# Per-block pipelining of the closing add, final norm and output store, with clean-up of unused names in the encoder kernel

A Trainium2 kernel in raw Bass, reviewed for correctness before it was run.

## The reference

~~~python
import math
import jax, jax.numpy as jnp
from jax import lax
import numpy as np
D_MODEL = 2048
BATCH = 1
SEQ = 256
DEPTH = 1
MEM_LEN = 256
RWKV_HEADS = 16
RWKV_HEAD_DIM = 64
RWKV_WIDTH = RWKV_HEADS * RWKV_HEAD_DIM
ATT_Q_HEADS = 16
ATT_KV_HEADS = 4
ATT_HEAD_DIM = 64
ATT_WIDTH = ATT_Q_HEADS * ATT_HEAD_DIM
ATT_KV_WIDTH = ATT_KV_HEADS * ATT_HEAD_DIM
MIX_WIDTH = RWKV_WIDTH + ATT_WIDTH
WINDOW = 128
BLOCK = 128
DECAY_RANK = 96
ICLR_RANK = 96
VRES_RANK = 64
GATE_RANK = 256
GN_EPS = 64e-5
RWKV_COLS = 3 * RWKV_WIDTH + 2 * DECAY_RANK + 2 * ICLR_RANK + GATE_RANK
IN_COLS = RWKV_COLS + ATT_WIDTH + 2 * ATT_KV_WIDTH
N_BUCKETS = 32
MAX_DISTANCE = 128
XATT_HEADS = 4
XATT_HEAD_DIM = 128
XATT_WIDTH = XATT_HEADS * XATT_HEAD_DIM
N_GROUPS = 4
EXPERTS_PER_GROUP = 8
TOP_K = 2
D_EXPERT = 512
EPS = 1e-6
NEG_INF = -1e30
kernel_name = "hymba_rwkv7_swa_hmoe_encoder"
def _split(x, sizes):
    idx, acc = [], 0
    for s in sizes[:-1]:
        acc += s
        idx.append(acc)
    return jnp.split(x, idx, axis=-1)
def rms_norm(x, g):
    xf = x.astype(jnp.float32)
    y = xf * lax.rsqrt(jnp.mean(xf * xf, axis=-1, keepdims=True) + EPS)
    return (y * g.astype(jnp.float32)).astype(x.dtype)
def centred_shift(u, mu_prev, mu_next):
    prev = jnp.pad(u, ((0, 0), (1, 0), (0, 0)))[:, :-1]
    nxt = jnp.pad(u, ((0, 0), (0, 1), (0, 0)))[:, 1:]
    return u + mu_prev * (prev - u) + mu_next * (nxt - u)
def _rwkv7_step(S, inp):
    r, w, k, v, a, b = inp
    Sa = jnp.einsum('zbhvk,zbhk->zbhv', S, a)
    S = S * w[..., None, :] + Sa[..., :, None] * b[..., None, :] + v[..., :, None] * k[..., None, :]
    return S, jnp.einsum('zbhvk,zbhk->zbhv', S, r)
def rwkv7_bidirectional(u, v_first, decay_w0, decay_w2, iclr_a0, iclr_a2, gate_w2, vres,
                        k_k, k_a, r_k, ln_g, ln_b):
    B, T, _ = u.shape
    C, H, N = RWKV_WIDTH, RWKV_HEADS, RWKV_HEAD_DIM
    f32 = jnp.float32
    r, k, v, wd, ad, gd = _split(u, (C, C, C, 2 * DECAY_RANK, 2 * ICLR_RANK, GATE_RANK))
    wd = wd.reshape(B, T, 2, DECAY_RANK)
    ad = ad.reshape(B, T, 2, ICLR_RANK)
    w_pre = (decay_w0 + jnp.einsum('btzr,zrc->btzc', jnp.tanh(wd), decay_w2)).astype(f32)
    decay = jnp.exp(-jnp.exp(-jax.nn.softplus(-w_pre) - 0.5))
    a = jax.nn.sigmoid((iclr_a0 + jnp.einsum('btzr,zrc->btzc', ad, iclr_a2)).astype(f32))
    g = jax.nn.sigmoid(gd) @ gate_w2
    if vres is None:
        v_first = v
    else:
        v0, v1, v2 = vres
        v = v + (v_first - v) * jax.nn.sigmoid(v0 + (v @ v1) @ v2)
    kk = (k * k_k).astype(f32).reshape(B, T, H, N)
    kk = kk / jnp.maximum(jnp.sqrt(jnp.sum(kk * kk, axis=-1, keepdims=True)), 1e-12)
    kd = k.astype(f32)[:, :, None, :] * (1.0 + (a - 1.0) * k_a.astype(f32))
    def per_dir(t):
        t = t.reshape(B, T, 2, H, N)
        t = jnp.stack([t[:, :, 0], jnp.flip(t[:, :, 1], axis=1)])
        return jnp.moveaxis(t, 2, 0)
    def shared(t):
        t = t.astype(f32).reshape(B, T, H, N)
        return jnp.moveaxis(jnp.stack([t, jnp.flip(t, axis=1)]), 2, 0)
    kk_s = shared(kk)
    xs = (shared(r), per_dir(decay), per_dir(kd), shared(v), -kk_s, kk_s * per_dir(a))
    S0 = jnp.zeros((2, B, H, N, N), f32)
    _, ys = lax.scan(_rwkv7_step, S0, xs)
    y = jnp.moveaxis(ys[:, 0] + jnp.flip(ys[:, 1], axis=0), 0, 1)
    mu = jnp.mean(y, axis=-1, keepdims=True)
    var = jnp.mean((y - mu) ** 2, axis=-1, keepdims=True)
    yn = ((y - mu) * lax.rsqrt(var + GN_EPS)).reshape(B, T, C) * ln_g + ln_b
    rh = r.astype(f32).reshape(B, T, H, N)
    kb = (kd[:, :, 0] + kd[:, :, 1]).reshape(B, T, H, N)
    bonus = jnp.sum(rh * kb * r_k.astype(f32).reshape(H, N), axis=-1, keepdims=True) * v.astype(f32).reshape(B, T, H, N)
    out = (yn + bonus.reshape(B, T, C)) * g
    return out.astype(u.dtype), v_first
def t5_bucket(rel):
    nb = N_BUCKETS // 2
    max_exact = nb // 2
    ret = jnp.where(rel > 0, nb, 0)
    n = jnp.abs(rel)
    large = max_exact + (jnp.log(jnp.maximum(n, max_exact).astype(jnp.float32) / max_exact)
                         / math.log(MAX_DISTANCE / max_exact) * (nb - max_exact)).astype(jnp.int32)
    large = jnp.minimum(large, nb - 1)
    return ret + jnp.where(n < max_exact, n, large)
def window_attention(q, k, v, sink, rel_bias_table):
    B, T = q.shape[:2]
    nb = T // BLOCK
    G = ATT_Q_HEADS // ATT_KV_HEADS
    f32 = jnp.float32
    qb = q.astype(f32).reshape(B, nb, BLOCK, ATT_KV_HEADS, G, ATT_HEAD_DIM)
    def band(t):
        tp = jnp.pad(t.astype(f32), ((0, 0), (BLOCK, BLOCK), (0, 0), (0, 0)))
        return jnp.concatenate([tp[:, o:o + T].reshape(B, nb, BLOCK, ATT_KV_HEADS, ATT_HEAD_DIM)
                                for o in (0, BLOCK, 2 * BLOCK)], axis=2)
    kb, vb = band(k), band(v)
    s = jnp.einsum('bnikgd,bnjkd->bnkgij', qb, kb) * (ATT_HEAD_DIM ** -0.5)
    i = jnp.arange(BLOCK)[:, None]
    j = jnp.arange(3 * BLOCK)[None, :]
    rel = j - BLOCK - i
    bias = rel_bias_table[t5_bucket(rel)].astype(f32)
    bias = jnp.transpose(bias, (2, 0, 1)).reshape(ATT_KV_HEADS, G, BLOCK, 3 * BLOCK)
    key_pos = jnp.arange(nb)[:, None, None] * BLOCK - BLOCK + j[None]
    mask = (jnp.abs(rel)[None] <= WINDOW) & (key_pos >= 0) & (key_pos < T)
    s = jnp.where(mask[None, :, None, None], s + bias, NEG_INF)
    sk = sink.astype(f32).reshape(ATT_KV_HEADS, G, 1)
    m = jnp.maximum(jnp.max(s, axis=-1), sk)
    p = jnp.exp(s - m[..., None])
    denom = jnp.sum(p, axis=-1) + jnp.exp(sk - m)
    o = jnp.einsum('bnkgij,bnjkd->bnikgd', p, vb)
    o = o / jnp.transpose(denom, (0, 1, 4, 2, 3))[..., None]
    return o.reshape(B, T, ATT_WIDTH).astype(q.dtype)
def memory_cross_attention(h, mem_n, wq, wk, wv, wo):
    B, T, _ = h.shape
    M = mem_n.shape[1]
    q = (h @ wq).reshape(B, T, XATT_HEADS, XATT_HEAD_DIM).astype(jnp.float32)
    k = (mem_n @ wk).reshape(B, M, XATT_HEADS, XATT_HEAD_DIM).astype(jnp.float32)
    v = (mem_n @ wv).reshape(B, M, XATT_HEADS, XATT_HEAD_DIM)
    s = jnp.einsum('bthd,bmhd->bhtm', q, k) * (XATT_HEAD_DIM ** -0.5)
    p = jax.nn.softmax(s, axis=-1).astype(v.dtype)
    o = jnp.einsum('bhtm,bmhd->bthd', p, v).reshape(B, T, XATT_WIDTH)
    return o @ wo
def hierarchical_moe(h, w_coarse, b_coarse, w_fine, b_fine, w_gate, w_up, w_down):
    B, T, D = h.shape
    xf = h.reshape(B * T, D)
    cl = (xf @ w_coarse).astype(jnp.float32) + b_coarse
    cp = jax.nn.softmax(cl, axis=-1)
    p_g, g_idx = lax.top_k(cp, 1)
    g_oh = jax.nn.one_hot(g_idx[:, 0], N_GROUPS, dtype=jnp.float32)
    fl = (xf @ w_fine).astype(jnp.float32).reshape(-1, N_GROUPS, EXPERTS_PER_GROUP) + b_fine
    fl_sel = jnp.sum(fl * g_oh[:, :, None], axis=1)
    top_v, top_i = lax.top_k(fl_sel, TOP_K)
    top_w = jax.nn.softmax(top_v, axis=-1) * p_g
    fine_gate = jnp.sum(jax.nn.one_hot(top_i, EXPERTS_PER_GROUP, dtype=jnp.float32) * top_w[..., None], axis=1)
    gate = g_oh[:, :, None] * fine_gate[:, None, :]
    y = jnp.zeros_like(xf)
    for grp in range(N_GROUPS):
        hg = jax.nn.silu(jnp.einsum('nd,edf->nef', xf, w_gate[grp])) * jnp.einsum('nd,edf->nef', xf, w_up[grp])
        hg = hg * gate[:, grp, :, None].astype(hg.dtype)
        y = y + jnp.einsum('nef,efd->nd', hg, w_down[grp])
    return y.reshape(B, T, D)
def setup_inputs(seed: int = 0) -> dict:
    key = jax.random.key(seed)
    ks = iter(jax.random.split(key, 48))
    f32 = jnp.float32
    def nrm(shape, scale):
        return scale * jax.random.normal(next(ks), shape, f32)
    def unif(shape, lo, hi):
        return jax.random.uniform(next(ks), shape, f32, lo, hi)
    C, L = RWKV_WIDTH, DEPTH
    return {
        "x": nrm((BATCH, SEQ, D_MODEL), 1.0),
        "mem": nrm((BATCH, MEM_LEN, D_MODEL), 1.0),
        "w_in": nrm((L, D_MODEL, IN_COLS), D_MODEL ** -0.5),
        "shift_prev": unif((L, RWKV_COLS), 0.0, 0.5),
        "shift_next": unif((L, RWKV_COLS), 0.0, 0.5),
        "decay_w0": unif((L, 2, C), -4.0, 1.0),
        "decay_w2": nrm((L, 2, DECAY_RANK, C), 0.5 * DECAY_RANK ** -0.5),
        "iclr_a0": nrm((L, 2, C), 0.5),
        "iclr_a2": nrm((L, 2, ICLR_RANK, C), 0.5 * ICLR_RANK ** -0.5),
        "gate_w2": nrm((L, GATE_RANK, C), GATE_RANK ** -0.5),
        "vres_v0": nrm((L - 1, C), 0.5),
        "vres_w1": nrm((L - 1, C, VRES_RANK), C ** -0.5),
        "vres_w2": nrm((L - 1, VRES_RANK, C), 0.5 * VRES_RANK ** -0.5),
        "k_k": 0.85 + nrm((L, C), 0.1),
        "k_a": 1.0 + nrm((L, C), 0.1),
        "r_k": nrm((L, C), 0.1),
        "ln_x_gain": 1.0 + nrm((L, C), 0.1),
        "ln_x_bias": nrm((L, C), 0.02),
        "att_sink": nrm((L, ATT_Q_HEADS), 1.0),
        "att_out_gain": 1.0 + nrm((L, ATT_WIDTH), 0.1),
        "rel_bias_table": nrm((N_BUCKETS, ATT_Q_HEADS), 0.5),
        "w_out": nrm((L, MIX_WIDTH, D_MODEL), MIX_WIDTH ** -0.5),
        "norm_mix": 1.0 + nrm((L, D_MODEL), 0.05),
        "norm_xatt": 1.0 + nrm((L, D_MODEL), 0.05),
        "mem_norm": 1.0 + nrm((L, D_MODEL), 0.05),
        "xatt_wq": nrm((L, D_MODEL, XATT_WIDTH), D_MODEL ** -0.5),
        "xatt_wk": nrm((L, D_MODEL, XATT_WIDTH), D_MODEL ** -0.5),
        "xatt_wv": nrm((L, D_MODEL, XATT_WIDTH), D_MODEL ** -0.5),
        "xatt_wo": nrm((L, XATT_WIDTH, D_MODEL), XATT_WIDTH ** -0.5),
        "norm_moe": 1.0 + nrm((L, D_MODEL), 0.05),
        "router_coarse_w": nrm((L, D_MODEL, N_GROUPS), D_MODEL ** -0.5),
        "router_coarse_b": nrm((L, N_GROUPS), 0.01),
        "router_fine_w": nrm((L, D_MODEL, N_GROUPS * EXPERTS_PER_GROUP), D_MODEL ** -0.5),
        "router_fine_b": nrm((L, N_GROUPS, EXPERTS_PER_GROUP), 0.01),
        "expert_w_gate": nrm((L, N_GROUPS, EXPERTS_PER_GROUP, D_MODEL, D_EXPERT), D_MODEL ** -0.5),
        "expert_w_up": nrm((L, N_GROUPS, EXPERTS_PER_GROUP, D_MODEL, D_EXPERT), D_MODEL ** -0.5),
        "expert_w_down": nrm((L, N_GROUPS, EXPERTS_PER_GROUP, D_EXPERT, D_MODEL), D_EXPERT ** -0.5),
        "final_norm": 1.0 + nrm((D_MODEL,), 0.05),
    }
def reference(x, mem, w_in, shift_prev, shift_next, decay_w0, decay_w2, iclr_a0, iclr_a2, gate_w2,
              vres_v0, vres_w1, vres_w2, k_k, k_a, r_k, ln_x_gain, ln_x_bias, att_sink, att_out_gain,
              rel_bias_table, w_out, norm_mix, norm_xatt, mem_norm, xatt_wq, xatt_wk, xatt_wv, xatt_wo,
              norm_moe, router_coarse_w, router_coarse_b, router_fine_w, router_fine_b,
              expert_w_gate, expert_w_up, expert_w_down, final_norm):
    B, T, _ = x.shape
    h = x
    v_first = None
    for l in range(DEPTH):
        hn = rms_norm(h, norm_mix[l])
        proj = hn @ w_in[l]
        u_r, q, k, v = _split(proj, (RWKV_COLS, ATT_WIDTH, ATT_KV_WIDTH, ATT_KV_WIDTH))
        u_r = centred_shift(u_r, shift_prev[l], shift_next[l])
        vres = None if l == 0 else (vres_v0[l - 1], vres_w1[l - 1], vres_w2[l - 1])
        y_r, v_first = rwkv7_bidirectional(u_r, v_first, decay_w0[l], decay_w2[l], iclr_a0[l], iclr_a2[l],
                                           gate_w2[l], vres, k_k[l], k_a[l], r_k[l], ln_x_gain[l], ln_x_bias[l])
        y_a = window_attention(q.reshape(B, T, ATT_Q_HEADS, ATT_HEAD_DIM),
                               k.reshape(B, T, ATT_KV_HEADS, ATT_HEAD_DIM),
                               v.reshape(B, T, ATT_KV_HEADS, ATT_HEAD_DIM),
                               att_sink[l], rel_bias_table)
        y_a = rms_norm(y_a, att_out_gain[l])
        h = h + jnp.concatenate([y_r, y_a], axis=-1) @ w_out[l]
        hn = rms_norm(h, norm_xatt[l])
        mem_n = rms_norm(mem, mem_norm[l])
        h = h + memory_cross_attention(hn, mem_n, xatt_wq[l], xatt_wk[l], xatt_wv[l], xatt_wo[l])
        hn = rms_norm(h, norm_moe[l])
        h = h + hierarchical_moe(hn, router_coarse_w[l], router_coarse_b[l], router_fine_w[l], router_fine_b[l],
                                 expert_w_gate[l], expert_w_up[l], expert_w_down[l])
    return rms_norm(h, final_norm)
_drawn_inputs = setup_inputs
def setup_inputs(seed=0):
    import zlib
    import numpy as np
    out = dict(_drawn_inputs(seed))
    spreads = {}
    factors = {'decay_w2': 3.734,
     'ln_x_bias': 3.565,
     'att_sink': 4.889,
     'norm_xatt': 8.0,
     'mem_norm': 6.33,
     'router_coarse_b': 24.576,
     'router_fine_b': 55.554,
     'norm_moe': 7.739}
    for name, (base, spread) in spreads.items():
        noise = np.random.default_rng([zlib.crc32(name.encode()), seed]).standard_normal(out[name].shape)
        drawn = base * np.exp(spread * noise) if base else spread * noise
        out[name] = __import__('jax').numpy.asarray(drawn.astype(out[name].dtype))
    for name, factor in factors.items():
        out[name] = (out[name] * factor).astype(out[name].dtype)
    return out
~~~

## The kernel before

This version passed the check below.

Parts that the change does not touch are left out, as marked.

~~~python
import math
from contextlib import ExitStack
import numpy as np
import concourse.bass as bass
from concourse import mybir
F32 = mybir.dt.float32
I32 = mybir.dt.int32
ALU = mybir.AluOpType
ACT = mybir.ActivationFunctionType
AX = mybir.AxisListType
ds = bass.ds
P = 128
D, T, TB = 2048, 256, 2
KD = D // P
C = 1024
CT = C // P
DR = 96
CH = 64
NCH = T // CH
AH = 16
BAND = 3 * P
XH, XD = 4, 128
NE, NG, EPG, F = 32, 4, 8, 512
NR = NG + NE
EPS, GN_EPS = 1e-6, 64e-5
C0 = math.exp(-0.5)
CAP = 64
BIG = 4096.0
SLOT = KD * F
ID, BO, MK, SU, ON, IO, SM, TV, DI, HB = 0, 128, 256, 768, 896, 1024, 1088, 1344, 1348, 1356
NCST = 1357
P_MIX, P_XATT, P_MEM, P_SP, P_SN = 0, 16, 32, 64, 94
# ... lines 33 to 78 left out
def encoder(nc, a, out):
    with ExitStack() as ctx:
        def sb(name, shape, dt=F32):
            return ctx.enter_context(nc.sbuf_tensor(name, shape, dt))
        def sem(name):
            return ctx.enter_context(nc.semaphore(name))
# ... lines 85 to 97 left out
        ps = ctx.enter_context(nc.psum_tensor("ps", [P, 8, 512], F32))
# ... lines 99 to 132 left out
        W = ringf[:, SLOT:3 * SLOT]
        AR = W[:, 0:2048].rearrange("p (z e m t) -> p z e m t", z=2, e=2, m=2)
        BT = W[:, 2048:2560].rearrange("p (z t) -> p z t", z=2)
        KT = W[:, 2560:3072].rearrange("p (z t) -> p z t", z=2)
        BKh = W[:, 3072:4096].rearrange("p (m z t) -> p m z t", m=2, z=2)
        GB = W[:, 4096:6144].rearrange("p (g e m t) -> p g e m t", g=4, e=2, m=2)
        GK = W[:, 6144:8192].rearrange("p (g e m t) -> p g e m t", g=4, e=2, m=2)
        X = W[:, 8192:9216].rearrange("p (g m e n) -> p g m e n", g=4, m=2, e=2)
        PT = W[:, 9216:10240].rearrange("p (g e n) -> p g e n", g=4, e=2)
        PN = W[:, 10240:11264].rearrange("p (g e n) -> p g e n", g=4, e=2)
        BKx = W[:, 11264:13312].rearrange("p (g c m n) -> p g c m n", g=4, c=2, m=2)
        RH = W[:, 13312:13824].rearrange("p (g t) -> p g t", g=4)
        TT = W[:, 13824:14848].rearrange("p (g c n) -> p g c n", g=4, c=2)
        SS = W[:, 14848:15360].rearrange("p (z i n) -> p z i n", z=2, i=2)
# ... lines 147 to 166 left out
        OH = hnT[:].rearrange("p c t -> p (c t)").rearrange("p (b e c) -> p b e c", b=2, e=NE)
# ... lines 168 to 173 left out
        wrel = nc.dram_tensor("wrel", (AH, 512), F32)
        y_dram = nc.dram_tensor("y_dram", (4 * T, D // 2), F32)
        w_in = a["w_in"].rearrange("(k p) n -> p k n", p=P)
        w_out = a["w_out"].rearrange("(k p) n -> p k n", p=P)
        RC = 3 * C
# ... lines 179 to 183 left out
        stream += [(a["xatt_wo"].rearrange("(k p) n -> p k n", p=P), D)]
        where = [n % 3 for n in range(11)] + [(n + 1) % 3 for n in range(11, 19)]
        uses = [where[:n + 1].count(where[n]) for n in range(19)]
        static = [where.count(s) for s in range(3)]
        pieces = [8 if n in (8, 9) else 1 for n in range(19)]
        arrived = [16 * sum(pieces[m] for m in range(n + 1) if where[m] == where[n]) for n in range(19)]
        begun = [max(arrived[n] for n in range(19) if where[n] == s) for s in range(3)]
        S_GATE, S_UP, S_DOWN = 2, 0, 1
        L_OUT, L_K, L_V, L_Q, L_O = 11, 15, 16, 17, 18
        landed = [sem(f"landed{s}") for s in range(3)]
        used = [sem(f"used{s}") for s in range(3)]
        names = """x_in cst_in par_in par_in_pool lora_in rel_in sink_in wrel_out bias_in x2_in mem_in gain_in route_in
        scattered y_in out_done praw_zero prm_tr prm_ok dve_chain dve_chain2 act_chain
        sq_done var_done std_done rw_nrm rw_vare rw_std hn_done hn_tr hn_ev_a hn_ev_v raw_zero kx_zero tile_mm tile_ev tile_sh lora_act
        lora_mm lora_ev v_tr v_ev rel_mm rel_ok sc_mm sc_sum sc_max pr_done pt_tr pt_ev o_mm ya_done ya_sq ya_var ya_hn
        ya_tr ya_ev rw_zero rw_sq rw_n2 rw_bonus_in rw_bon rw_bon_ev rw_q rw_exp rw_prep rw_n2e rw_y0e rw_gram rw_mask rw_vp rw_x0
        rw_x0ev rw_xm rw_xa rw_pt rw_pte rw_tr rw_pne rw_rh rw_rhe rw_tt rw_tte rw_y0 rw_s rw_se rw_ys rw_yp
        rw_mu rw_dsq rw_var rw_out op_mm op_add xk_mm xk_ev xs_mm xs_max xs_exp xs_p xs_tr xs_trev xo_mm xo_ev
        xw_mm xw_add r_mm r_m r_pos r_posok r_oh r_ohv r_tab r_tabok r_cnt r_cntv
        m_gate m_sil m_up m_hg m_tr m_xe m_htr m_hT m_dn m_ya m_yv fin_h fin_sq fin_o sidx_ok rows_out pool_step""".split()
        S = {n: sem(n) for n in names}
        block = ctx.enter_context(nc.Block())
        norm_ready = [None]
        RWK_DVE = [0]
        def rows(eng, part, done="par_in"):
            def by(v, n):
                return v.rearrange("(r n) -> r n", n=n)
            todo = [(0, r, by(a[name], P)) for r, name in ((P_MIX, "norm_mix"), (P_XATT, "norm_xatt"), (P_MEM, "mem_norm"))]
            for r, name in ((P_SP, "shift_prev"), (P_SN, "shift_next")):
                todo += [(0, r, by(a[name][0:RC], P)), (0, r + 24, by(a[name][RC:RC + 4 * DR], DR)),
                         (0, r + 28, by(a[name][RC + 4 * DR:RC + 640], P))]
            todo += [(1, r - P, a[name].rearrange("z (r n) -> (z r) n", n=P)) for r, name in ((P_W0, "decay_w0"), (P_A0, "iclr_a0"))]
            todo += [(1, r - P, by(a[name], P)) for r, name in ((P_KK, "k_k"), (P_KA, "k_a"), (P_RK, "r_k"), (P_LG, "ln_x_gain"),
                                                               (P_LB, "ln_x_bias"), (P_AG, "att_out_gain"))]
            eng.wait_ge(S["praw_zero"], 1)
            for i, r, src in todo[part::3]:
                eng.dma_start(praw[r:r + src.shape[0], i, 0:src.shape[1]], src).then_inc(S[done], 16)
        @block.sync
        def _(sp):
            xv = a["x"].rearrange("(b p) d -> p b d", p=P)
            sp.dma_start(tokA[:], xv).then_inc(S["x_in"], 16)
            for n in range(19):
                s = where[n]
                src, w = stream[n]
                dst = slot_d(s) if w == D else slot_k(s, w)
                if uses[n] > 1:
                    sp.wait_ge(used[s], uses[n] - 1)
                if n == 1:
                    rows(sp, 1)
                if n == 2:
                    sp.wait_ge(S["prm_tr"], 1)
                if n == 12:
                    sp.wait_ge(S["rw_yp"], CT)
                if n in (8, 9):
                    for j in range(4):
                        d = dst[:, :, P * j:P * j + P].rearrange("p k (e n) -> p k e n", e=2)
                        v = src.rearrange("p k (e j n) -> p k e j n", e=2, j=4)[:, :, :, j, :]
                        for e in range(2):
                            sp.dma_start(d[:, :, e], v[:, :, e]).then_inc(landed[s], 16)
                else:
                    sp.dma_start(dst, src).then_inc(landed[s], 16)
            def weights(s, name, e):
                dst = slot_d(s) if s == S_DOWN else slot_k(s)
                sp.dma_start(dst, a[name][ds(e, 1)].rearrange("o (k p) n -> p (o k) n", p=P)).then_inc(landed[s], 16)
            def expert(e, j):
                sp.wait_ge(S["m_gate"], j + 1)
                weights(S_GATE, "wg", e)
                sp.wait_ge(S["m_up"], j + 1)
                weights(S_UP, "wu", e)
                sp.wait_ge(S["m_dn"], 2 * j + 1)
                weights(S_DOWN, "wd", e)
            for s, name in ((S_GATE, "wg"), (S_UP, "wu"), (S_DOWN, "wd")):
                sp.wait_ge(used[s], static[s])
                weights(s, name, 0)
            sp.wait_ge(S["r_cntv"], 1)
            blocks = sp.value_load(nblk[0:1, 0:1], min_val=1, max_val=T // CAP)
            with sp.Fori(0, NE - 1) as e:
                expert(e + 1, e + 1)
            with sp.If(blocks > 1):
                with sp.Fori(1, blocks) as b:
                    with sp.Fori(0, NE) as e:
                        expert(e, b * NE + e)
            sp.wait_ge(S["rows_out"], blocks * NE + 1)
            yv = y_dram.ap().rearrange("(b p r h) d -> p b r (h d)", p=P, r=2, h=2)
            for b in range(TB):
                sp.dma_start(slot_d(S_UP)[:, 2 * b:2 * b + 2, :], yv[:, b]).then_inc(S["y_in"], 16)
            ov = out.rearrange("(b p) d -> p b d", p=P)
            sp.wait_ge(S["fin_o"], 2)
            sp.dma_start(ov, tokA[:]).then_inc(S["out_done"], 16)
            sp.wait_ge(S["out_done"], 16)
        @block.gpsimd
        def _(pool):
            pool.memset(praw[:, :, :], 0.0).then_inc(S["praw_zero"], 1)
            pool.memset(raw[:, :, 0:1], 0.0)
            pool.memset(raw[:, :, T + 1:T + 2], 0.0).then_inc(S["raw_zero"], 1)
            pool.memset(exps[:, 0:8], 0.0)
            rows(pool, 2, "par_in_pool")
            pool.wait_ge(S["hn_done"], 1)
            pool.memset(tokAf[:, 2048:3072], 0.0).then_inc(S["kx_zero"], 1)
            pool.wait_ge(used[2], 3)
            for dst, src in ((bucket, a["bucket"]), (relT, a["rel_bias_table"]), (band, a["band"])):
                pool.dma_start(dst, src).then_inc(S["rel_in"], 16)
            pool.wait_ge(S["tile_sh"], 30)
            pool.dma_start(sinkb, bass.AP(tensor=a["att_sink"].tensor, offset=0, ap=[[0, P], [1, AH]])).then_inc(S["sink_in"], 16)
            pool.wait_ge(S["rel_ok"], 1)
            pool.dma_start(wrel.ap(), relw).then_inc(S["wrel_out"], 16)
            pool.wait_ge(S["wrel_out"], 16)
            toep = bass.AP(tensor=wrel, offset=0, ap=[[1, P], [512, AH], [1, BAND]])
            pool.dma_start(bias, toep).then_inc(S["bias_in"], 16)
            pool.wait_ge(S["sc_sum"], 16)
            pool.memset(W[:, 0:2048], 0.0)
            pool.memset(W[:, 11264:13312], 0.0)
            pool.memset(W[:, 14848:15360], 0.0).then_inc(S["rw_zero"], 1)
            pool.wait_ge(S["rw_xa"], 24 * (CT - 1) + 24)
            pool.dma_start(tokA[:], a["x"].rearrange("(b p) d -> p b d", p=P)).then_inc(S["x2_in"], 16)
            pool.dma_start(memtok, a["mem"].rearrange("(b p) d -> p b d", p=P)).then_inc(S["mem_in"], 16)
            pool.wait_ge(S["hn_tr"], 16)
# ... lines 301 to 309 left out
            def scatter(e, j):
# ... lines 311 to 315 left out
                pool.indirect_dma_start(y_dram.ap(), bass.IndirectOffsetOnAxis(sidx[:, 0:1], 0), ysb, None,
                                        bounds_check=4 * T - 1, oob_is_err=False).then_inc(S["scattered"], 16)
                pool.wait_ge(S["scattered"], 16 * j + 16)
                pool.sem_inc(S["rows_out"], 1)
            pool.wait_ge(S["r_cntv"], 1)
            blocks = pool.value_load(nblk[0:1, 0:1], min_val=1, max_val=T // CAP)
            with pool.Fori(0, blocks) as b:
                pool.wait_ge(S["r_cnt"], b + 1)
                pool.sem_inc(S["pool_step"], 1)
                with pool.Fori(0, NE) as e:
                    scatter(e, b * NE + e)
        def stat(n, k):
            return st[:, n * 6 + 2 * k:n * 6 + 2 * k + 2]
        LORA_BANKS = ((4, 5, 6), (7, 0, 1))
        NORMS = [(tokA, tokB, tokB, hnT, P_MIX), (memtok, tokB, memtok, memT, P_MEM),
                 (tokA, tokB, tokB, hnT, P_XATT), (tokA, tokB, tokB, hnT, None)]
        @block.scalar
        def _(act):
            ac = Chain(act, S["act_chain"])
            A = nc.scalar.activation
# ... lines 336 to 340 left out
            def squares(n, ready, value):
                src, junk = NORMS[n][0], NORMS[n][1]
                act.wait_ge(ready, value)
                for b in range(TB):
                    A(junk[:, b, :], src[:, b, :], ACT.Square, accum_out=stat(n, 0)[:, b:b + 1]).then_inc(S["sq_done"], 1)
            def std(n, turn_):
                act.wait_ge(S["var_done"], turn_)
                A(stat(n, 2), stat(n, 1), ACT.Sqrt).then_inc(S["std_done"], 1)
            def turned(n):
                dst, g = NORMS[n][3], NORMS[n][4]
# ... lines 351 to 353 left out
                        src = ps[:, k // 2, T * (c % 2):T * (c % 2) + T]
                        if g is None:
                            ins = A(dst[:, c, :], src, ACT.Copy)
                        else:
                            ins = A(dst[:, c, :], src, ACT.Copy, scale=prm[:, g + c:g + c + 1])
                    ins.then_inc(S["hn_ev_a"], 1)
            squares(0, S["x_in"], 16)
            std(0, 1)
            act.wait_ge(S["prm_ok"], 1)
            turned(0)
            def tile_raw(m, t, rows_):
                act.wait_ge(S["tile_mm"], m + 1)
                act.wait_ge(S["tile_sh"], m - 1) if t >= 2 else None
                A(raw[0:rows_, t % 2, 1:T + 1], ps[0:rows_, t % 4, 0:T], ACT.Copy).then_inc(S["tile_ev"], 1)
            act.wait_ge(S["raw_zero"], 1)
            for m in range(6):
                tile_raw(m, m, DR if m < 4 else P)
            act.wait_ge(S["tile_sh"], 6)
            A(lact[0:DR, 0:2, :], lact[0:DR, 0:2, :], ACT.Tanh).then_inc(S["lora_act"], 1)
            A(lact[:, 4:6, :], lact[:, 4:6, :], ACT.Sigmoid).then_inc(S["lora_act"], 1)
            for c in range(CT):
                act.wait_ge(S["lora_mm"], c + 1)
                b0, b1, b2 = LORA_BANKS[c % 2]
                for z in range(2):
                    A(sw[:, z, c, :], ps[:, b0, T * z:T * z + T], ACT.Sigmoid, bias=prm[:, P_W0 + 8 * z + c:P_W0 + 8 * z + c + 1])
                    A(aa[:, z, c, :], ps[:, b1, T * z:T * z + T], ACT.Sigmoid, bias=prm[:, P_A0 + 8 * z + c:P_A0 + 8 * z + c + 1])
                A(gg[:, c, :], ps[:, b2, 0:T], ACT.Copy).then_inc(S["lora_ev"], 1)
            with act.Fori(0, 2) as i:
                for t in range(12):
# ... lines 383 to 394 left out
            for n in range(4):
                act.wait_ge(S["v_tr"], n + 1)
                A(Vtok[:, n // 2, F * (n % 2):F * (n % 2) + F], ps[:, n, :], ACT.Copy).then_inc(S["v_ev"], 1)
            def pt_out(i):
                act.wait_ge(S["pt_tr"], i + 1)
                if i >= 2:
                    act.wait_ge(S["o_mm"], i - 1)
                A(probT[:, i % 2].rearrange("p e b q -> p (e b q)"), ps[:, 2 + i % 2, :], ACT.Copy).then_inc(S["pt_ev"], 1)
            for i in range(17):
                if i < 16:
                    jq, qb = i // 2, i % 2
                    act.wait_ge(S["sc_max"], i + 1)
                    for e in range(2):
                        h = 8 * (jq // 4) + jq % 4 + 4 * e
                        ins = A(prob[:, i % 2, e, :], prob[:, i % 2, e, :], ACT.Exp, bias=negm[:, qb, h:h + 1],
                                accum_out=den[:, qb, h:h + 1])
                    ins.then_inc(S["pr_done"], 1)
                if i >= 1:
                    pt_out(i - 1)
            gam = exps[:, 0:8]
            def exponentials(p, half):
                if half == 0:
                    act.wait_ge(S["rw_q"], p + 1)
                    A(ew[:, E_R0], ew[:, Q0], ACT.Exp, scale=-C0)
                    A(ew[:, E_B0], ew[:, Q0], ACT.Exp, scale=C0)
                    A(ew[:, E_A0], ew[:, QA], ACT.Exp, scale=-C0)
                    A(gam[:, 0:3], exps[:, 16:19], ACT.Exp, scale=-C0).then_inc(S["rw_exp"], 1)
                else:
                    A(ew[:, E_R1], ew[:, Q1], ACT.Exp, scale=-C0)
                    A(ew[:, E_B1], ew[:, Q1], ACT.Exp, scale=C0)
                    A(ew[:, E_A1], ew[:, CS1], ACT.Exp, scale=C0)
                    A(gam[:, 5:8], exps[:, 28:31], ACT.Exp, scale=-C0).then_inc(S["rw_exp"], 1)
            def key_norm(p):
                act.wait_ge(S["rw_n2e"], p + 1)
                A(ew[:, SQ], ew[:, SQ], ACT.Sqrt).then_inc(S["rw_nrm"], 1)
            def head_std(p):
                act.wait_ge(S["rw_vare"], p + 1)
                A(VAR, VAR, ACT.Sqrt).then_inc(S["rw_std"], 1)
            act.wait_ge(S["sc_sum"], 17)
            A(skt, skt, ACT.Exp).then_inc(S["ya_sq"], 1)
            act.wait_ge(S["ya_done"], 18)
            for b in range(TB):
                A(yajunk[:, b, :], ya[:, b, :], ACT.Square, accum_out=stat(4, 0)[:, b:b + 1]).then_inc(S["ya_sq"], 1)
# ... lines 438 to 515 left out
            for b in range(TB):
                act.wait_ge(S["xw_add"], 4 * b + 4)
                A(tokB[:, b, :], tokA[:, b, :], ACT.Square, accum_out=stat(3, 0)[:, b:b + 1]).then_inc(S["sq_done"], 1)
                act.wait_ge(S["var_done"], 5 + b)
                A(stat(3, 2)[:, b:b + 1], stat(3, 1)[:, b:b + 1], ACT.Sqrt).then_inc(S["std_done"], 1)
            turned(3)
            act.wait_ge(S["r_m"], 1)
# ... lines 523 to 540 left out
                        for h in range(2):
                            ins = A(tab[CAP * h:CAP * h + CAP].rearrange("p j v -> p (j v)"), ps[0:CAP, 7, 0:2 * NE], ACT.Copy)
                        ins.then_inc(S["r_tabok"], 1)
                    if not last:
                        x_out(j + 1)
                    act.wait_ge(S["rows_out"], j + 1)
                    act.wait_ge(S["m_dn"], 2 * j + 2)
                    A(ysb[:, 0:F], ps[:, 4, :], ACT.Copy).then_inc(S["m_ya"], 1)
                job(b * NE, first=True)
                with act.Fori(1, NE - 1) as e:
                    job(b * NE + e)
                job(b * NE + (NE - 1), last=True)
            act.wait_ge(S["fin_sq"], 1)
            for b in range(TB):
                A(tokB[:, b, :], tokA[:, b, :], ACT.Square, accum_out=stat(5, 0)[:, b:b + 1]).then_inc(S["sq_done"], 1)
            std(5, 7)
        @block.vector
        def _(dve):
            dc = Chain(dve, S["dve_chain"])
            dc.fresh = S["dve_chain2"]
            V = nc.vector
            def rstd(n, width, eps, turn_):
                V.tensor_scalar(stat(n, 1), stat(n, 0), 1.0 / width, eps, ALU.mult, ALU.add).then_inc(S["var_done"], 1)
                dve.wait_ge(S["std_done"], turn_)
                dc.link(V.reciprocal(stat(n, 2), stat(n, 2)))
            def normed(n):
                src, _, dst, _, _ = NORMS[n]
                dve.wait_ge(S["sq_done"], 2 * n + 2)
                rstd(n, D, EPS, n + 1 if n == 0 else n + 2)
                for b in range(TB):
                    ins = V.tensor_scalar(dst[:, b, :], src[:, b, :], stat(n, 2)[:, b:b + 1], None, ALU.mult)
                    if b == 0:
                        dc.add(ins)
                    else:
                        ins.then_inc(S["hn_done"], 1)
            def normed_moe(b):
                dve.wait_ge(S["xw_add"], 4 * b + 4)
                dve.wait_ge(S["sq_done"], 7 + b)
                one = slice(b, b + 1)
                V.tensor_scalar(stat(3, 1)[:, one], stat(3, 0)[:, one], 1.0 / D, EPS, ALU.mult, ALU.add).then_inc(S["var_done"], 1)
                dve.wait_ge(S["std_done"], 5 + b)
                dc.link(V.reciprocal(stat(3, 2)[:, one], stat(3, 2)[:, one]))
                dve.wait_ge(S["gain_in"], 32)
                V.scalar_tensor_tensor(tokB[:, b, :], tokA[:, b, :], stat(3, 2)[:, one], gain_moe, ALU.mult, ALU.mult).then_inc(S["fin_h"], 1)
            def turned(n):
                dst, g = NORMS[n][3], NORMS[n][4]
                for k in range(0, KD, 4):
                    dve.wait_ge(S["hn_tr"], KD // 2 * n + k // 2 + 1)
                    for c in (k, k + 1):
                        src = ps[:, k // 2, T * (c % 2):T * (c % 2) + T]
                        if g is None:
                            ins = V.tensor_copy(dst[:, c, :], src)
                        else:
                            ins = V.tensor_scalar(dst[:, c, :], src, prm[:, g + c:g + c + 1], None, ALU.mult)
                    ins.then_inc(S["hn_ev_v"], 1)
            normed(0)
            dve.wait_ge(S["prm_tr"], 1)
            V.tensor_copy(prm[:, 0:208], ps[:, 7, 0:208]).then_inc(S["prm_ok"], 1)
            dve.wait_ge(S["prm_ok"], 1)
            turned(0)
            dc.link(V.tensor_tensor(dprm[:, 0:30], prm[:, P_SP:P_SP + 30], prm[:, P_SN:P_SN + 30], ALU.add))
            dc.link(V.tensor_scalar(dprm[:, 0:30], dprm[:, 0:30], -1.0, 1.0, ALU.mult, ALU.add))
            dc.link(V.tensor_scalar(dprm[:, 30:38], prm[:, P_KA:P_KA + 8], -1.0, 1.0, ALU.mult, ALU.add))
            def shift(m, t, dst, col, rows_):
# ... lines 605 to 607 left out
                dc.link(V.scalar_tensor_tensor(o, r[:, 0:T], prm[0:rows_, col(P_SP)], o, ALU.mult, ALU.add))
                V.scalar_tensor_tensor(dst, r[:, 2:T + 2], prm[0:rows_, col(P_SN)], o, ALU.mult, ALU.add).then_inc(S["tile_sh"], 1)
            dve.wait_ge(S["hn_done"], 1)
            for m in range(6):
                rows_ = DR if m < 4 else P
                shift(m, m, lact[0:rows_, m, :], lambda o: slice(o + 24 + m, o + 25 + m), rows_)
            dve.wait_ge(S["lora_ev"], CT)
            with dve.Fori(0, 2) as i:
                dc.enter(i, 24)
# ... lines 617 to 619 left out
                dc.leave(24, 2)
            dve.wait_ge(S["rel_mm"], 1)
            V.tensor_tensor(relw, ps[0:AH, 4, :], band, ALU.add).then_inc(S["rel_ok"], 1)
            dve.wait_ge(S["bias_in"], 16)
            dve.wait_ge(S["sink_in"], 16)
            def o_out(i):
                jq, qb = i // 2, i % 2
                h = 8 * (jq // 4) + jq % 4
                dve.wait_ge(S["o_mm"], i + 1)
                dst = ya[:, qb, :].rearrange("p (h n) -> p h n", n=64)[:, h:h + 5:4, :]
                V.tensor_copy(dst, ps[:, 4 + i % 2, 0:P].rearrange("p (e n) -> p e n", e=2)).then_inc(S["ya_done"], 1)
            for i in range(18):
                if i < 16:
                    jq, qb = i // 2, i % 2
                    h = 8 * (jq // 4) + jq % 4
                    hs = slice(h, h + 5, 4)
                    dve.wait_ge(S["sc_mm"], i + 1)
                    if i >= 2:
                        dve.wait_ge(S["pt_tr"], i - 1)
                    pr = prob[:, i % 2]
                    last = BAND - 1 - (P if qb == 0 else 0)
                    keys = slice(last, last - T if last >= T else None, -1)
                    V.scalar_tensor_tensor(pr, ps[:, i % 2, :].rearrange("p (e j) -> p e j", e=2), 0.125,
                                           bias[:, hs, keys], ALU.mult, ALU.add).then_inc(S["sc_sum"], 1)
                    dve.wait_ge(S["sc_sum"], i + 1)
                    dc.link(V.tensor_reduce(negm[:, qb, hs], pr, AX.X, ALU.max))
                    dc.link(V.tensor_tensor(negm[:, qb, hs], negm[:, qb, hs], sinkb[:, hs], ALU.max))
                    V.tensor_scalar(negm[:, qb, hs], negm[:, qb, hs], -1.0, None, ALU.mult).then_inc(S["sc_max"], 1)
                if i >= 2:
                    o_out(i - 2)
            dve.wait_ge(S["sc_max"], 16)
            V.tensor_tensor(skt, negm, sinkb.unsqueeze(1).broadcast_to([P, 2, AH]), ALU.add).then_inc(S["sc_sum"], 1)
            dve.wait_ge(S["ya_sq"], 1)
            dc.link(V.tensor_tensor(den, den, skt, ALU.add))
            dc.link(V.reciprocal(den, den))
# ... lines 655 to 858 left out
            PER = 58
# ... lines 860 to 967 left out
            dc.link(V.tensor_reduce(cnt[:, 0:1], cnt[:, 1:4], AX.X, ALU.add))
            V.tensor_scalar(nblk[:], cnt[:, 0:1], 1.0, None, ALU.add).then_inc(S["r_cntv"], 1)
            for n in ("m_hg", "m_hT", "m_yv"):
                dve.sem_inc(S[n], 1)
# ... lines 972 to 989 left out
                with dve.Fori(0, NE) as e:
                    j = b * NE + e
                    dve.wait_ge(S["m_up"], j + 2)
                    dve.wait_ge(S["m_sil"], j + 2)
                    dve.wait_ge(S["m_htr"], j + 1)
                    V.scalar_tensor_tensor(hg, ps[:, 1, 0:T], tab[:, ds(e, 1), 1], sil, ALU.mult, ALU.mult).then_inc(S["m_hg"], 1)
                    dve.wait_ge(S["m_htr"], j + 2)
                    V.tensor_copy(hgT, ps[:, 6, 0:T]).then_inc(S["m_hT"], 1)
                    dve.wait_ge(S["rows_out"], j + 1)
                    dve.wait_ge(S["m_dn"], 2 * j + 3)
                    V.tensor_copy(ysb[:, F:2 * F], ps[:, 5, :]).then_inc(S["m_yv"], 1)
            dc.after_passes()
            dve.wait_ge(S["y_in"], 32)
            yy = slot_d(S_UP)
            for k in range(2):
                for b in range(TB):
                    ins = V.tensor_tensor(tokA[:, b, :], tokA[:, b, :], yy[:, 2 * b + k, :], ALU.add)
                    if k == 1 and b == 1:
                        ins.then_inc(S["fin_sq"], 1)
                    else:
                        dc.add(ins)
                if k == 0:
                    dc.sync()
            dve.wait_ge(S["sq_done"], 10)
            rstd(5, D, EPS, 7)
            for b in range(TB):
                V.scalar_tensor_tensor(tokA[:, b, :], tokA[:, b, :], stat(5, 2)[:, b:b + 1], gain_fin, ALU.mult, ALU.mult).then_inc(S["fin_o"], 1)
        @block.tensor
        def _(pe):
            mm = nc.tensor.matmul
            tr = nc.tensor.transpose
            pe.wait_ge(S["cst_in"], 16)
            pe.wait_ge(S["par_in"], 16 * 12)
            pe.wait_ge(S["par_in_pool"], 16 * 5)
            for i in range(2):
                ins = tr(ps[:, 7, P * i:P * i + P], praw[:, i, :], ident)
            ins.then_inc(S["prm_tr"], 1)
            def turn(n):
                src = NORMS[n][2]
                for k in range(KD):
                    for b in range(TB):
                        o = T * (k % 2) + P * b
                        ins = tr(ps[:, k // 2, o:o + P], src[:, b, P * k:P * k + P], ident)
                    if k % 2:
                        ins.then_inc(S["hn_tr"], 1)
            def landing(n):
                pe.wait_ge(landed[where[n]], arrived[n])
            pe.wait_ge(S["prm_ok"], 1)
            pe.wait_ge(S["hn_done"], 1)
            turn(0)
            pe.wait_ge(S["hn_ev_a"], 4)
            pe.wait_ge(S["hn_ev_v"], 4)
            def tile(m, t, w, free_after=None):
                rows_ = w(0)
                for k in range(KD):
                    lhs = w(1, k)
                    ins = mm(ps[0:rows_, t % 4, 0:T], lhs, hnT[:, k, :], start=k == 0, stop=k == KD - 1)
                ins.then_inc(S["tile_mm"], 1)
            def cols(s, w, o, n):
                view = slot_k(s, w)
                return lambda *x: n if x[0] == 0 else view[:, x[1], o:o + n]
            def free_slot(s):
                pe.engine_nop().then_inc(used[s], 1) if hasattr(pe, "engine_nop") else pe.nop().then_inc(used[s], 1)
            def leave(s, m):
                pe.wait_ge(S["tile_mm"], m)
                pe.sem_inc(used[s], 1)
            landing(0)
            for m in range(4):
                tile(m, m, cols(0, 384, DR * m, DR))
            leave(0, 4)
            landing(1)
            for m in range(4, 6):
                pe.wait_ge(S["tile_ev"], m - 3)
                tile(m, m, cols(1, 256, P * (m - 4), P))
            leave(1, 6)
            pe.wait_ge(S["lora_in"], 48)
            pe.wait_ge(S["lora_act"], 2)
            for c in range(CT):
                if c >= 2:
                    pe.wait_ge(S["lora_ev"], c - 1)
                b0, b1, b2 = LORA_BANKS[c % 2]
                q = slice(P * c, P * c + P)
                for z in range(2):
                    mm(ps[:, b0, T * z:T * z + T], dw2[:, z, q], lact[0:DR, z, :], start=True, stop=True)
                    mm(ps[:, b1, T * z:T * z + T], aw2[:, z, q], lact[0:DR, 2 + z, :], start=True, stop=True)
                for k in range(2):
                    ins = mm(ps[:, b2, 0:T], gw2[:, k, q], lact[:, 4 + k, :], start=k == 0, stop=k == 1)
                ins.then_inc(S["lora_mm"], 1)
            pe.wait_ge(S["lora_ev"], CT)
            with pe.Fori(0, 2) as i:
                for t in range(12):
                    s = (2 + t // 4) % 3
                    if t % 4 == 0:
                        pe.wait_ge(landed[s], 16 * (i + uses[2 + t // 4]))
                    pe.wait_ge(S["tile_ev"], 12 * i + t + 3)
                    tile(None, 2 + t, cols(s, F, P * (t % 4), P))
                    if t % 4 == 3:
                        leave(s, 12 * i + t + 7)
            for m in range(30, 42):
                n = 8 + (m - 30) // 4
                s = where[n]
                if (m - 30) % 4 == 0:
                    landing(n)
                pe.wait_ge(S["tile_ev"], m - 3)
                if m == 38:
                    pe.wait_ge(S["rel_in"], 48)
                    mm(ps[0:AH, 4, :], relT, bucket, start=True, stop=True).then_inc(S["rel_mm"], 1)
                if m < 38:
                    tile(m, m, cols(s, F, P * ((m - 30) % 4), P))
                elif m < 40:
                    tile(m, m, cols(s, F, P * (m - 38), P))
                else:
                    b = m - 40
                    for k in range(KD):
                        ins = mm(ps[:, m % 4, 0:T], hnT[:, k, P * b:P * b + P], slot_k(s)[:, k, T:2 * T], start=k == 0, stop=k == KD - 1)
                    ins.then_inc(S["tile_mm"], 1)
                if (m - 30) % 4 == 3:
                    leave(s, m + 1)
            pe.wait_ge(S["tile_sh"], 30)
            pe.wait_ge(S["tile_ev"], 42)
            for n in range(4):
                b = n // 2
                for c in range(4):
                    ins = tr(ps[:, n, P * c:P * c + P], rkv[:, 16 + 4 * (n % 2) + c, P * b:P * b + P], ident)
                ins.then_inc(S["v_tr"], 1)
            pe.wait_ge(S["v_ev"], 4)
            pe.wait_ge(S["rel_ok"], 1)
            def scores(i):
                jq, qb = i // 2, i % 2
                if i >= 2:
                    pe.wait_ge(S["sc_sum"], i - 1)
                mm(ps[:, i % 2, :], qT[:, jq, P * qb:P * qb + P], kx[:, jq // 4].rearrange("p e t -> p (e t)"), start=True, stop=True).then_inc(S["sc_mm"], 1)
            def turn_p(i):
                pe.wait_ge(S["pr_done"], i + 1)
                if i >= 2:
                    pe.wait_ge(S["pt_ev"], i - 1)
                for e in range(2):
                    for b in range(TB):
                        o = P * (2 * e + b)
                        ins = tr(ps[:, 2 + i % 2, o:o + P], prob[:, i % 2, e, P * b:P * b + P], ident)
                ins.then_inc(S["pt_tr"], 1)
            def values(i):
                G = i // 8
                pe.wait_ge(S["pt_ev"], i + 1)
                if i >= 2:
                    pe.wait_ge(S["ya_done"], i - 1)
                for e in range(2):
                    for b in range(TB):
                        ins = mm(ps[:, 4 + i % 2, 64 * e:64 * e + 64], probT[:, i % 2, e, b, :],
                                 vtok[:, b, 64 * (2 * G + e):64 * (2 * G + e) + 64], start=b == 0, stop=b == 1)
                ins.then_inc(S["o_mm"], 1)
            for i in range(18):
                if i < 16:
# ... lines 1143 to 1147 left out
            ones2 = cst[:, BO:BO + P]
            pe.wait_ge(S["rw_sq"], 1)
            mm(ps[:, 7, 0:T], ones2, ew[:, SQ], start=True, stop=True).then_inc(S["rw_n2"], 1)
            pe.wait_ge(S["ya_hn"], 2)
            for c in range(CT):
                for b in range(TB):
                    ins = tr(ps[:, c, P * b:P * b + P], ya[:, b, P * c:P * c + P], ident)
                ins.then_inc(S["ya_tr"], 1)
            pe.wait_ge(S["rw_zero"], 1)
            pe.wait_ge(S["rw_bonus_in"], 1)
            pe.wait_ge(S["ya_ev"], 8)
            mm(ps[:, 0, 0:T], ones2, ew[:, BON], start=True, stop=True).then_inc(S["rw_bon"], 1)
            def pair_(p, first, last):
                pe.wait_ge(S["rw_prep"], p + 1)
                for g in range(4):
                    z, b = g // 2, g % 2
                    if g == 0 and not first:
                        pe.wait_ge(S["rw_y0e"], p)
                    if g == 2 and not first:
                        pe.wait_ge(S["rw_yp"], p)
                    rhs = AR[:, z, :, :, P * b:P * b + P].rearrange("p e m t -> p (e m) t")
                    mm(ps[:, 2 * g, :], BT[:, z, P * b:P * b + P], rhs, start=True, stop=True)
# ... lines 1170 to 1336 left out
            MM = rt[:, 388:452].rearrange("p (b n) -> p b n", b=2)
# ... lines 1338 to 1403 left out
def kernel(**inputs):
# ... lines 1405 to 1419 left out
    aps = {n: nc.dram_tensor(f"in_{n}", v.shape, F32, kind="ExternalInput").ap() for n, v in arrays.items()}
    out = nc.dram_tensor("out", (T, D), F32, kind="ExternalOutput").ap()
# ... lines 1422 to 1425 left out
~~~

## The change

The tail of the encoder used to load both token blocks of the expert output, add them, take one norm over both and store once. It now works block by block. Each 128-token block has its own load semaphore, its add feeds the ScalarE square straight away, and its result is stored as soon as it is scaled, so loads overlap adds, adds overlap squares, and the first store overlaps the scaling of the second block. The per-block variance and reciprocal steps move into a helper shared with the MoE norm. Semaphores, lists, arguments and a helper that no longer serve a purpose are dropped.

~~~diff
--- before.py
+++ after.py
@@ -192,20 +192,18 @@
         L_OUT, L_K, L_V, L_Q, L_O = 11, 15, 16, 17, 18
         landed = [sem(f"landed{s}") for s in range(3)]
         used = [sem(f"used{s}") for s in range(3)]
         names = """x_in cst_in par_in par_in_pool lora_in rel_in sink_in wrel_out bias_in x2_in mem_in gain_in route_in
-        scattered y_in out_done praw_zero prm_tr prm_ok dve_chain dve_chain2 act_chain
+        scattered y_in0 y_in1 out_done praw_zero prm_tr prm_ok dve_chain dve_chain2 act_chain
         sq_done var_done std_done rw_nrm rw_vare rw_std hn_done hn_tr hn_ev_a hn_ev_v raw_zero kx_zero tile_mm tile_ev tile_sh lora_act
-        lora_mm lora_ev v_tr v_ev rel_mm rel_ok sc_mm sc_sum sc_max pr_done pt_tr pt_ev o_mm ya_done ya_sq ya_var ya_hn
-        ya_tr ya_ev rw_zero rw_sq rw_n2 rw_bonus_in rw_bon rw_bon_ev rw_q rw_exp rw_prep rw_n2e rw_y0e rw_gram rw_mask rw_vp rw_x0
-        rw_x0ev rw_xm rw_xa rw_pt rw_pte rw_tr rw_pne rw_rh rw_rhe rw_tt rw_tte rw_y0 rw_s rw_se rw_ys rw_yp
+        lora_mm lora_ev v_tr v_ev rel_mm rel_ok sc_mm sc_sum sc_max pr_done pt_tr pt_ev o_mm ya_done ya_sq ya_hn
+        ya_tr ya_ev rw_zero rw_sq rw_n2 rw_bonus_in rw_bon rw_q rw_exp rw_prep rw_n2e rw_y0e rw_gram rw_mask rw_vp rw_x0
+        rw_x0ev rw_xm rw_xa rw_pt rw_pte rw_tr rw_pne rw_rh rw_tt rw_tte rw_y0 rw_s rw_se rw_ys rw_yp
         rw_mu rw_dsq rw_var rw_out op_mm op_add xk_mm xk_ev xs_mm xs_max xs_exp xs_p xs_tr xs_trev xo_mm xo_ev
         xw_mm xw_add r_mm r_m r_pos r_posok r_oh r_ohv r_tab r_tabok r_cnt r_cntv
         m_gate m_sil m_up m_hg m_tr m_xe m_htr m_hT m_dn m_ya m_yv fin_h fin_sq fin_o sidx_ok rows_out pool_step""".split()
         S = {n: sem(n) for n in names}
         block = ctx.enter_context(nc.Block())
-        norm_ready = [None]
-        RWK_DVE = [0]
         def rows(eng, part, done="par_in"):
             def by(v, n):
                 return v.rearrange("(r n) -> r n", n=n)
             todo = [(0, r, by(a[name], P)) for r, name in ((P_MIX, "norm_mix"), (P_XATT, "norm_xatt"), (P_MEM, "mem_norm"))]
@@ -265,13 +263,14 @@
                         expert(e, b * NE + e)
             sp.wait_ge(S["rows_out"], blocks * NE + 1)
             yv = y_dram.ap().rearrange("(b p r h) d -> p b r (h d)", p=P, r=2, h=2)
             for b in range(TB):
-                sp.dma_start(slot_d(S_UP)[:, 2 * b:2 * b + 2, :], yv[:, b]).then_inc(S["y_in"], 16)
+                sp.dma_start(slot_d(S_UP)[:, 2 * b:2 * b + 2, :], yv[:, b]).then_inc(S[f"y_in{b}"], 16)
             ov = out.rearrange("(b p) d -> p b d", p=P)
-            sp.wait_ge(S["fin_o"], 2)
-            sp.dma_start(ov, tokA[:]).then_inc(S["out_done"], 16)
-            sp.wait_ge(S["out_done"], 16)
+            for b in range(TB):
+                sp.wait_ge(S["fin_o"], b + 1)
+                sp.dma_start(ov[:, b], tokA[:, b, :]).then_inc(S["out_done"], 16)
+            sp.wait_ge(S["out_done"], 32)
         @block.gpsimd
         def _(pool):
             pool.memset(praw[:, :, :], 0.0).then_inc(S["praw_zero"], 1)
             pool.memset(raw[:, :, 0:1], 0.0)
@@ -362,9 +361,10 @@
             act.wait_ge(S["prm_ok"], 1)
             turned(0)
             def tile_raw(m, t, rows_):
                 act.wait_ge(S["tile_mm"], m + 1)
-                act.wait_ge(S["tile_sh"], m - 1) if t >= 2 else None
+                if t >= 2:
+                    act.wait_ge(S["tile_sh"], m - 1)
                 A(raw[0:rows_, t % 2, 1:T + 1], ps[0:rows_, t % 4, 0:T], ACT.Copy).then_inc(S["tile_ev"], 1)
             act.wait_ge(S["raw_zero"], 1)
             for m in range(6):
                 tile_raw(m, m, DR if m < 4 else P)
@@ -549,12 +549,14 @@
                 job(b * NE, first=True)
                 with act.Fori(1, NE - 1) as e:
                     job(b * NE + e)
                 job(b * NE + (NE - 1), last=True)
-            act.wait_ge(S["fin_sq"], 1)
-            for b in range(TB):
+            for b in range(TB):
+                act.wait_ge(S["fin_sq"], b + 1)
                 A(tokB[:, b, :], tokA[:, b, :], ACT.Square, accum_out=stat(5, 0)[:, b:b + 1]).then_inc(S["sq_done"], 1)
-            std(5, 7)
+            for b in range(TB):
+                act.wait_ge(S["var_done"], 7 + b)
+                A(stat(5, 2)[:, b:b + 1], stat(5, 1)[:, b:b + 1], ACT.Sqrt).then_inc(S["std_done"], 1)
         @block.vector
         def _(dve):
             dc = Chain(dve, S["dve_chain"])
             dc.fresh = S["dve_chain2"]
@@ -572,17 +574,19 @@
                     if b == 0:
                         dc.add(ins)
                     else:
                         ins.then_inc(S["hn_done"], 1)
+            def block_rstd(n, b, turn_):
+                one = slice(b, b + 1)
+                V.tensor_scalar(stat(n, 1)[:, one], stat(n, 0)[:, one], 1.0 / D, EPS, ALU.mult, ALU.add).then_inc(S["var_done"], 1)
+                dve.wait_ge(S["std_done"], turn_)
+                dc.link(V.reciprocal(stat(n, 2)[:, one], stat(n, 2)[:, one]))
             def normed_moe(b):
                 dve.wait_ge(S["xw_add"], 4 * b + 4)
                 dve.wait_ge(S["sq_done"], 7 + b)
-                one = slice(b, b + 1)
-                V.tensor_scalar(stat(3, 1)[:, one], stat(3, 0)[:, one], 1.0 / D, EPS, ALU.mult, ALU.add).then_inc(S["var_done"], 1)
-                dve.wait_ge(S["std_done"], 5 + b)
-                dc.link(V.reciprocal(stat(3, 2)[:, one], stat(3, 2)[:, one]))
+                block_rstd(3, b, 5 + b)
                 dve.wait_ge(S["gain_in"], 32)
-                V.scalar_tensor_tensor(tokB[:, b, :], tokA[:, b, :], stat(3, 2)[:, one], gain_moe, ALU.mult, ALU.mult).then_inc(S["fin_h"], 1)
+                V.scalar_tensor_tensor(tokB[:, b, :], tokA[:, b, :], stat(3, 2)[:, b:b + 1], gain_moe, ALU.mult, ALU.mult).then_inc(S["fin_h"], 1)
             def turned(n):
                 dst, g = NORMS[n][3], NORMS[n][4]
                 for k in range(0, KD, 4):
                     dve.wait_ge(S["hn_tr"], KD // 2 * n + k // 2 + 1)
@@ -998,22 +1002,16 @@
                     dve.wait_ge(S["rows_out"], j + 1)
                     dve.wait_ge(S["m_dn"], 2 * j + 3)
                     V.tensor_copy(ysb[:, F:2 * F], ps[:, 5, :]).then_inc(S["m_yv"], 1)
             dc.after_passes()
-            dve.wait_ge(S["y_in"], 32)
             yy = slot_d(S_UP)
-            for k in range(2):
-                for b in range(TB):
-                    ins = V.tensor_tensor(tokA[:, b, :], tokA[:, b, :], yy[:, 2 * b + k, :], ALU.add)
-                    if k == 1 and b == 1:
-                        ins.then_inc(S["fin_sq"], 1)
-                    else:
-                        dc.add(ins)
-                if k == 0:
-                    dc.sync()
-            dve.wait_ge(S["sq_done"], 10)
-            rstd(5, D, EPS, 7)
-            for b in range(TB):
+            for b in range(TB):
+                dve.wait_ge(S[f"y_in{b}"], 16)
+                dc.link(V.tensor_tensor(tokA[:, b, :], tokA[:, b, :], yy[:, 2 * b, :], ALU.add))
+                V.tensor_tensor(tokA[:, b, :], tokA[:, b, :], yy[:, 2 * b + 1, :], ALU.add).then_inc(S["fin_sq"], 1)
+            for b in range(TB):
+                dve.wait_ge(S["sq_done"], 9 + b)
+                block_rstd(5, b, 7 + b)
                 V.scalar_tensor_tensor(tokA[:, b, :], tokA[:, b, :], stat(5, 2)[:, b:b + 1], gain_fin, ALU.mult, ALU.mult).then_inc(S["fin_o"], 1)
         @block.tensor
         def _(pe):
             mm = nc.tensor.matmul
@@ -1038,30 +1036,28 @@
             pe.wait_ge(S["hn_done"], 1)
             turn(0)
             pe.wait_ge(S["hn_ev_a"], 4)
             pe.wait_ge(S["hn_ev_v"], 4)
-            def tile(m, t, w, free_after=None):
+            def tile(t, w):
                 rows_ = w(0)
                 for k in range(KD):
                     lhs = w(1, k)
                     ins = mm(ps[0:rows_, t % 4, 0:T], lhs, hnT[:, k, :], start=k == 0, stop=k == KD - 1)
                 ins.then_inc(S["tile_mm"], 1)
             def cols(s, w, o, n):
                 view = slot_k(s, w)
                 return lambda *x: n if x[0] == 0 else view[:, x[1], o:o + n]
-            def free_slot(s):
-                pe.engine_nop().then_inc(used[s], 1) if hasattr(pe, "engine_nop") else pe.nop().then_inc(used[s], 1)
             def leave(s, m):
                 pe.wait_ge(S["tile_mm"], m)
                 pe.sem_inc(used[s], 1)
             landing(0)
             for m in range(4):
-                tile(m, m, cols(0, 384, DR * m, DR))
+                tile(m, cols(0, 384, DR * m, DR))
             leave(0, 4)
             landing(1)
             for m in range(4, 6):
                 pe.wait_ge(S["tile_ev"], m - 3)
-                tile(m, m, cols(1, 256, P * (m - 4), P))
+                tile(m, cols(1, 256, P * (m - 4), P))
             leave(1, 6)
             pe.wait_ge(S["lora_in"], 48)
             pe.wait_ge(S["lora_act"], 2)
             for c in range(CT):
@@ -1081,9 +1077,9 @@
                     s = (2 + t // 4) % 3
                     if t % 4 == 0:
                         pe.wait_ge(landed[s], 16 * (i + uses[2 + t // 4]))
                     pe.wait_ge(S["tile_ev"], 12 * i + t + 3)
-                    tile(None, 2 + t, cols(s, F, P * (t % 4), P))
+                    tile(2 + t, cols(s, F, P * (t % 4), P))
                     if t % 4 == 3:
                         leave(s, 12 * i + t + 7)
             for m in range(30, 42):
                 n = 8 + (m - 30) // 4
@@ -1094,11 +1090,11 @@
                 if m == 38:
                     pe.wait_ge(S["rel_in"], 48)
                     mm(ps[0:AH, 4, :], relT, bucket, start=True, stop=True).then_inc(S["rel_mm"], 1)
                 if m < 38:
-                    tile(m, m, cols(s, F, P * ((m - 30) % 4), P))
+                    tile(m, cols(s, F, P * ((m - 30) % 4), P))
                 elif m < 40:
-                    tile(m, m, cols(s, F, P * (m - 38), P))
+                    tile(m, cols(s, F, P * (m - 38), P))
                 else:
                     b = m - 40
                     for k in range(KD):
                         ins = mm(ps[:, m % 4, 0:T], hnT[:, k, P * b:P * b + P], slot_k(s)[:, k, T:2 * T], start=k == 0, stop=k == KD - 1)
~~~

## The check

The check is the build for the chip, then a run in the instruction-level simulator with its race detector on. The run must end, and the outputs must be finite and agree with the reference within bounds. The ways it can end:

A. it passes
B. a data race: two accesses to the same memory (SBUF, PSUM or DRAM) that nothing orders, a PSUM bank conflict among them
C. a semaphore race: a wait that different increments can meet, or an increment or clear that is not ordered with a wait and can change what the wait sees
D. deadlock or hang: instructions wait on each other for ever, whether the build finds the cycle, the simulator stops, or the run times out
E. NaN or inf turns up in an output or on the way
F. wrong values: finite, but they differ from the reference by more than the check allows
G. a read of memory that was never written or still holds another tile's data, or an access out of bounds
H. the build refuses the kernel: no space, an operand or instruction that the hardware rules do not allow, or a check of the builder such as low-precision accumulation
I. the chip stops the program with an error

## The review, before the run

**y loads into `slot_d(S_UP)`.** SP still waits `rows_out >= blocks * NE + 1` before either load, so all scatters have landed, as before. Block b fills `[:, 2*b:2*b+2, :]` and posts 16 to its own `y_in{b}`. DVE waits 16 on that same semaphore and reads only `yy[:, 2*b]` and `yy[:, 2*b+1]`. With one semaphore per DMA, increments of the other transfer cannot meet the wait. Both names are in the list.

**tokA adds on DVE.** The second add reads what the first wrote. The first is under `dc.link`, which orders the same-engine read after write. `link` was already used after `dc.after_passes()`, for the old reciprocal. The second add posts `fin_sq`, now 2 in total, and ACT waits 1 then 2.

**ACT squares.** Square b reads `tokA[:, b]` after `fin_sq >= b+1` and writes `tokB[:, b]`. The expert gather's reads of tokB stay ordered through `rows_out`, then `y_in0`, then `fin_sq`. While ACT squares block 0, DVE adds into block 1, and those ranges are disjoint.

**sq_done.** Norms 0, 1 and 2 give 6 and norm 3 gives 8, so the final squares give 9 and 10. DVE waits `9 + b`. ACT posts them in order, so 9 means block 0.

**var_done / std_done.** Turns are 1 (mix), 2 (attention output, by the gap in `n + 1 if n == 0 else n + 2`), 3 and 4, then 5 and 6 (MoE). The tail now uses 7 and 8. ACT waits `7 + b` and `block_rstd(5, b, 7 + b)` waits the matching std.

**Deadlock.** DVE runs both adds without needing ACT. ACT runs both squares, then waits var 7. DVE posts 7 once sq 9 arrives, ACT returns std 7, DVE scales block 0 and posts var 8, and ACT returns std 8. There is no cycle.

**In-place scale.** The `scalar_tensor_tensor` reads and writes `tokA[:, b]`. DVE's own earlier add is covered by `fin_sq`, then ACT, then `sq_done`. ACT's read of that block is finished by `sq_done >= 9 + b`. The reciprocal is linked before its column is used as the scalar. The stat columns are separate fp32 words, a pattern that the MoE norm already uses.

**Output store.** SP waits `fin_o >= b + 1`, and DVE posts in order. The store of block 0 reads `tokA[:, 0]` while DVE writes only `tokA[:, 1]`. `ov[:, b]` and `tokA[:, b, :]` are both [128, 2048]. The two stores share `out_done`, but the only wait is for the full 32, which no partial mixture can satisfy.

**MoE norm refactor.** `block_rstd(3, b, 5 + b)` expands to the same instructions, waits and order. `stat(3, 2)[:, b:b + 1]` equals the old slice.

**tile and tile_raw.** `tile` never used `m` or `free_after`. Every visible call is changed, and `2 + t` still selects the bank inside the Fori. The `if t >= 2` statement equals the old conditional expression.

**Numerics.** Each token still sums h plus y0 plus y1 in the same order, with the same eps and width. Nothing changes in the arithmetic.

**Least trust.** The removed names are the weak point: `ya_var`, `rw_bon_ev`, `rw_rhe`, `norm_ready`, `RWK_DVE` and `free_slot`. A surviving use in code not shown would stop the build with a name or key error. The attention norm appears to use `var_done` turn 2, which leaves `ya_var` idle. The bonus bank can be covered by `rw_prep`. `rw_rhe` is the least certain, since its siblings such as `rw_tte` stay. Removing exactly these, while keeping close siblings, looks like a search for names without uses. The semaphore count falls by two, so space is no concern.

Chances: A 93%, B 2%, C 1%, D 1%, E 0.3%, F 0.7%, G 0.3%, H 1.5%, I 0.2%.

Forecast: A.

## The result

The version passed the check.

## Why

The version passed. The tail of the kernel carries most of the risk, and every place in it has an ordering line.

**The y loads.** SP issues two transfers into `slot_d(S_UP)` after the unchanged `sp.wait_ge(S["rows_out"], blocks * NE + 1)`. Each posts 16 to its own `y_in{b}`, and DVE waits `dve.wait_ge(S[f"y_in{b}"], 16)` before it reads `yy[:, 2 * b]` and `yy[:, 2 * b + 1]`. With the old single semaphore and waits of 16 and 32, early increments of the second transfer could have filled the first wait. The Trainium skill's page "DMA: Bandwidth & Descriptors" describes this case.

**The adds and squares.** The first add of a block is under `dc.link`, and the second add reads its result. The second posts `fin_sq`, which reaches 1 and then 2. ACT waits `fin_sq >= b + 1`, so square 1 starts only after block 1 is summed. Had the single `act.wait_ge(S["fin_sq"], 1)` stayed ahead of the loop, square 1 could have read block 1 while DVE was still adding into it.

**The counts.** `sq_done` stands at 6 after norms 0 to 2 and at 8 after the MoE norm, so the tail gives 9 and 10, and DVE waits `9 + b`. `var_done` and `std_done` stand at 6 after the MoE norm (its waits are `5 + b`), so the tail's turns are 7 and 8 on both sides. Had ACT kept `std(5, 7)`, it would have read the second column of `stat(5, 1)` before DVE wrote it, since DVE's write comes after its wait for `std_done` 7. It would also have posted `std_done` once only, so the wait for 8 would never end.

**No cycle.** DVE issues the adds of both blocks without needing ACT. ACT does both squares before it waits for `var_done` 7. DVE posts 7 on `sq_done` 9, gets `std_done` 7, scales block 0, and then does the same for block 1.

**Scale in place and store.** The last reader of a summed block on another engine is ACT's square, and `sq_done >= 9 + b` closes it before DVE overwrites that block. SP stores block b after `fin_o >= b + 1`. While block 0 is stored, the only part of `tokA` that DVE writes is `tokA[:, 1]`. Both stores share `out_done`, but the only wait is for the full 32, which needs both transfers complete. A wait for 16 placed after both stores had been issued would not have shown that the first one had landed.

**The helper and the clean-up.** `block_rstd(3, b, 5 + b)` gives the same instructions and waits as the lines it replaces. `tile` never used its first argument. Keeping the wrong argument in the Fori would have put `None` into `t % 4` and stopped the build. The passing build shows that no line executed while building still looks up `ya_var`, `rw_bon_ev`, `rw_rhe` or another removed name.

**Not settled.** The `Chain` class is among the lines left out, so how `link` forms its wait is taken from its use elsewhere and from the pass. Which semaphores took over the duty of the three removed ones, if they had any, cannot be read here. No timing is shown, so whether the overlap saves time is not run.

## On a chip

No chip run is shown, so timing and the real overlap of store, scale and square are open. The Trainium skill's page "VectorE: DVE Perf Modes" says that back-to-back Vector instructions do not make a read after write safe, so on a chip the two adds of a block rest on the wait that `dc.link` is taken to insert; the code shows the call but not its body.

## The review in hindsight

The forecast was right. The deciding step was counting the shared semaphores across the whole kernel: "Norms 0, 1 and 2 give 6 and norm 3 gives 8, so the final squares give 9 and 10", with the matching 7 and 8 for `var_done` and `std_done`. The other was seeing that the two loads no longer share a semaphore, while the two stores do and are waited for only at the full 32.

The review rightly put least trust in the removed names, where only the visible part could be searched. Calling the removal a search for unused names was an inference, and it was marked as one by the words "looks like".

One small gap remains. The tail replaces `dc.add` and `dc.sync` with `dc.link`, and loops elsewhere depend on fixed chain counts, as in `dc.enter(i, 24)` and `dc.leave(24, 2)`. The review did not say why those counts survive. The MoE helper keeps exactly one link per call as before, and the tail's extra links come after `dc.after_passes()`, outside the loops.

## What to carry to other kernels

When a whole-tensor stage is split into blocks, recount every shared semaphore from its earlier uses, and check that each producer posts once per block and each consumer waits for its own turn. Give each DMA in flight its own semaphore if anything waits for one of them alone; where several that are in flight together share one, check that no wait asks for less than the full sum of all of them. When names are deleted, search every use: a lookup left behind stops the build if it is executed, and a wait removed along with its semaphore may have carried an ordering.
